# A change to a kernel

A Trainium2 kernel in raw Bass. Each change is traced through the code before it is run; then its result is given, and at the end why.

## The inputs

From the reference program:

~~~python
D_MODEL = 1024
BATCH = 1
SEQ = 1024
DEPTH = 2
CHUNK = 64
HEAD_DIM = 64
MIX_WIDTH = D_MODEL
H_A = 4
BAND_A = 9
REL_CLIP = 128
H_B = 4
KV_B = 2
WINDOW_B = 128
BAND_B = WINDOW_B // CHUNK
H_C = 4
DQK_C = HEAD_DIM // 2
DV_C = HEAD_DIM
H_D = 4
H_IDX = 4
D_IDX = 32
TOPK_MAX = 256
Q_BLOCK = 128
D_FF = 4 * D_MODEL
ROPE_THETA = 10000.0
LN_EPS = 1e-5
DEEPNORM_ALPHA = (2 * DEPTH) ** 0.25
DEEPNORM_BETA = (8 * DEPTH) ** -0.25
IN_SIZES = (
    H_A * HEAD_DIM, H_A * HEAD_DIM, H_A * HEAD_DIM,
    H_B * HEAD_DIM, KV_B * HEAD_DIM, KV_B * HEAD_DIM,
    H_C * 2 * DQK_C, H_C * 2 * DQK_C, H_C * DV_C,
    H_D * HEAD_DIM, HEAD_DIM, HEAD_DIM,
    H_IDX * D_IDX, D_IDX, H_IDX,
)
P_IN = sum(IN_SIZES)
kernel_name = "hybrid_chunk_causal_headgroups"
_drawn_inputs = setup_inputs
def setup_inputs(seed: int = 0) -> dict:
    key = jax.random.key(seed)
    ks = jax.random.split(key, 11)
    f32 = jnp.float32
    return {
        "x": jax.random.normal(ks[0], (BATCH, SEQ, D_MODEL), f32),
        "w_in": jax.random.normal(ks[1], (DEPTH, D_MODEL, P_IN), f32) * D_MODEL ** -0.5,
        "rel_bias": jax.random.normal(ks[2], (DEPTH, H_A, 2 * REL_CLIP + 1), f32) * 0.1,
        "sinks": jax.random.normal(ks[3], (DEPTH, H_B), f32) * 0.5,
        "diff_lambda": jax.random.normal(ks[4], (DEPTH, 4, DQK_C), f32) * 0.1,
        "diff_subln_g": 1.0 + 0.02 * jax.random.normal(ks[5], (DEPTH, DV_C), f32),
        "w_out": jax.random.normal(ks[6], (DEPTH, MIX_WIDTH, D_MODEL), f32) * (MIX_WIDTH ** -0.5 * DEEPNORM_BETA),
        "ln_g": 1.0 + 0.02 * jax.random.normal(ks[7], (DEPTH, 2, D_MODEL), f32),
        "ln_b": 0.02 * jax.random.normal(ks[8], (DEPTH, 2, D_MODEL), f32),
        "w_up": jax.random.normal(ks[9], (DEPTH, D_MODEL, D_FF), f32) * D_MODEL ** -0.5,
        "w_down": jax.random.normal(ks[10], (DEPTH, D_FF, D_MODEL), f32) * (D_FF ** -0.5 * DEEPNORM_BETA),
    }
def setup_inputs(seed=0):
    import zlib
    import numpy as np
    out = dict(_drawn_inputs(seed))
    spreads = {}
    factors = {'rel_bias': 32.944, 'sinks': 8.0, 'diff_lambda': 6.775, 'diff_subln_g': 8.0}
    for name, (base, spread) in spreads.items():
        noise = np.random.default_rng([zlib.crc32(name.encode()), seed]).standard_normal(out[name].shape)
        drawn = base * np.exp(spread * noise) if base else spread * noise
        out[name] = __import__('jax').numpy.asarray(drawn.astype(out[name].dtype))
    for name, factor in factors.items():
        out[name] = (out[name] * factor).astype(out[name].dtype)
    return out
~~~

## The kernel

This version passes the check below. Parts that the changes do not touch are left out, as marked.

~~~python
from contextlib import ExitStack
import numpy as np
import concourse.bass as bass
from concourse import mybir
F32 = mybir.dt.float32
F32R = mybir.dt.float32r
BF16 = mybir.dt.bfloat16
I32 = mybir.dt.int32
U8 = mybir.dt.uint8
ALU = mybir.AluOpType
ACT = mybir.ActivationFunctionType
AX_X = mybir.AxisListType.X
D_MODEL, SEQ, DEPTH, CHUNK, HD = 1024, 1024, 2, 64, 64
P = 128
TILES = SEQ // P
KT = D_MODEL // P
H = 4
D_FF = 4 * D_MODEL
BAND_A, REL_CLIP = 9, 128
TOPK = 256
H_IDX, D_IDX = 4, 32
DQK_C = 32
LN_EPS = 1e-5
ALPHA = (2 * DEPTH) ** 0.25
BIG = 1e30
W = 512
BLK = 256
A_Q, A_K, A_V = 0, 256, 512
B_Q, B_K, B_V = 768, 1024, 1152
C_Q, C_K, C_V = 1280, 1536, 1792
D_Q, D_K, D_V = 2048, 2304, 2368
I_Q, P_IN = 2432, 2596
N_ABC, N_D, N_I = D_Q, I_Q - D_Q, P_IN - I_Q
GROUPS = [(I_Q, P_IN), (D_Q, I_Q)] + [(W * j, W * j + W) for j in (2, 3, 1, 0)]
RING = 4
RAW_RING = 3
V_ROW = H * (HD + 1)
BAND_T = 5
A_W = BAND_T * P
B_W = 2 * P
FF_CHUNKS = D_FF // W
FIRST_SEL = TOPK // P
SEL = list(range(FIRST_SEL, TILES))
SEL_N = [P * (i + 1) for i in SEL]
SEL_AT = [sum(SEL_N[:j]) for j in range(len(SEL))]
NSEL = len(SEL)
BY_DVE, BY_ACT = [4, 3, 1], [5, 2, 0]
COL = {j: c for c, j in enumerate(BY_DVE + BY_ACT)}
TAKE_AFTER = {10: 2, 23: 3}
PARTS = [(0, None), (1, 0), (1, 1)] + [(g, None) for g in range(2, len(GROUPS))]
SLAB_OUT = KT * len(PARTS)
SLAB_UP0 = SLAB_OUT + 2 * 2 * KT
LAST = FF_CHUNKS - 1
N_SLABS = SLAB_UP0 + 2 * KT + 2 * KT * LAST + 2 * KT
BY_SCALAR = list(range(KT + RING, 3 * KT)) + list(range(SLAB_OUT + RING, SLAB_UP0)) + list(range(N_SLABS - 2 * KT, N_SLABS))
def slab_up(c):
    return SLAB_UP0 if c == 0 else SLAB_UP0 + 2 * KT * c
def hidden_place(n):
    c, b = divmod(n, 8)
    half, f = divmod(b, 4) if c == 0 else (b % 2, b // 2)
    return c, f, half
def down_place(n):
    c, b = divmod(n, 16)
    if c < LAST:
        return c, b // 8, b % 8, b % 8
    half, col, t = b // 8, b // 4 % 2, b % 4
    return c, col, 4 * half + t, 4 * col + t
def slab_down(c):
    return SLAB_UP0 + 2 * KT * (c + 1) + (KT if c < LAST else 0)
def turn_bank(n):
    return 2 * (n % 4) + 1 if n >= 40 else n % 4
# ... lines 72 to 84 left out
def _plan_releases():
    used, out, sums = 0, [], {}
    for start, n, name, tail in sorted(slab_runs()):
        assert start == len(out)
        for _ in range(n - len(tail)):
            used += 1
            out.append(("w_used", used))
        for events in tail:
            sums[name] = sums.get(name, 0) + events
            out.append((name, sums[name]))
    assert len(out) == N_SLABS
    return out
RELEASE = _plan_releases()
HEADS = [(kind, h) for kind in "CABD" for h in range(H)]
DV = HD
JOBS = [(hd, m) for hd in range(len(HEADS)) for m in range(2 if HEADS[hd][0] == "C" else 1)]
C_JOBS = 2 * H
SCALE = {"A": HD ** -0.5, "B": HD ** -0.5, "C": DQK_C ** -0.5, "D": HD ** -0.5}
SLOT = [0, 1, 0, 1] + [2, 0, 1] * 4
STACK_DMAS = {"C": 12, "A": 6, "B": 6, "D": 6}
STACK_SLAB = SLAB_OUT + RING
def slot_before(hd):
    return max([g for g in range(hd) if SLOT[g] == SLOT[hd]], default=None)
def stacked_count(hd):
    return 16 * sum(STACK_DMAS[HEADS[g][0]] for g in range(hd + 1) if SLOT[g] == SLOT[hd])
def far_queries(kind, kt):
    return min(TILES, kt + {"A": BAND_T, "B": 2}.get(kind, TILES))
def key_order(kind, half):
    if kind == "B":
        return (0, 2, 1, 3) if half == 0 else (4, 6, 3, 5, 7)
    if kind == "A" and half:
        return (4, 0, 1, 2, 3, 5, 6, 7)
    return range(4 * half + 4)
def _steps():
    for job, (hd, _) in enumerate(JOBS):
        kind = HEADS[hd][0]
        for half in range(2):
            keys = key_order(kind, half)
            for at, kt in enumerate(keys):
                yield (job, kt, max(kt, 4 * half), min(far_queries(kind, kt), 4 * half + 4), half,
                       at == 0, at == len(keys) - 1)
STEPS = list(_steps())
N_STEPS = len(STEPS)
FIRST_STEP = [min(n for n, z in enumerate(STEPS) if z[0] == j) for j in range(len(JOBS))] + [N_STEPS]
HALF_END = [n for n, z in enumerate(STEPS) if z[6]]
HALF_OF = {n: m for m, n in enumerate(HALF_END)}
LAG, TURN_LAG = 2, 5
LAST_STEPS = TURN_LAG + 1
def first_key(kind, i):
    return {"A": max(0, i - BAND_T + 1), "B": max(0, i - 1)}.get(kind, 0)
def pieces(job):
    kind = HEADS[JOBS[job][0]][0]
    for i in range(TILES):
        k0 = first_key(kind, i)
        cut = max(k0, i - 1) if kind == "A" else min(i + 1, k0 + 4)
        if k0 < cut:
            yield i, 0, k0, cut
        if cut <= i:
            yield i, 1 if k0 < cut else 0, cut, i + 1
PIECES = [list(pieces(j)) for j in range(len(JOBS))]
PIECE_BASE = [sum(len(z) for z in PIECES[:j]) for j in range(len(JOBS) + 1)]
def at_step(n):
    if n >= N_STEPS:
        return len(JOBS) - 1, n - FIRST_STEP[-2], N_STEPS - FIRST_STEP[-2]
    j = STEPS[n][0]
    return j, n - FIRST_STEP[j], FIRST_STEP[j + 1] - FIRST_STEP[j]
def pieces_at(n):
    j, g, total = at_step(n)
    if j + 1 >= len(JOBS) or g >= total:
        return []
    span, count = -(-total * 5 // 8), len(PIECES[j + 1])
    return [p for p in range(count) if p * span // count == g]
def max_turn_at(n):
    j, g, total = at_step(n)
    return j + 1 < len(JOBS) and g == -(-total * 5 // 8) + 1
PAIR_JOB = {1: 1}
for _p in range(2, len(HEADS) // 2):
    PAIR_JOB[_p] = max(j for j, z in enumerate(JOBS) if z[0] == 2 * _p - 2)
def pair_turn_at(n):
    j, g, _ = at_step(n)
    for p, job in PAIR_JOB.items():
        if job == j and 1 <= g <= 4:
            return p, g - 1
    return None
def build(nc, x_in, w_in, bias_in, sinks_in, lam_in, subln_in, w_out, ln_g, ln_b, w_up, w_down,
          ident_in, cs64_in, cs32_in, bmask_in, lam0_in, selc_in, bias_t_in, resid, out):
    with ExitStack() as ctx:
# ... lines 172 to 177 left out
        S = {n: ctx.enter_context(nc.semaphore(n)) for n in sem_names}
        w_loaded = [ctx.enter_context(nc.semaphore(f"w_loaded{j}")) for j in range(RAW_RING)]
        stacked = [ctx.enter_context(nc.semaphore(f"stacked{j}")) for j in range(3)]
        const_loaded = ctx.enter_context(nc.semaphore("const_loaded"))
        x_first = [ctx.enter_context(nc.semaphore(f"x_first{t}")) for t in range(TILES)]
        at = [nc.sbuf_base]
        def region(n):
            at[0] = -(-at[0] // 32) * 32
            at[0] += n
            return at[0] - n
        def tensor(name, shape, dtype, offset=None):
            size = int(np.prod(shape[1:])) * mybir.dt.size(dtype)
            return nc.alloc_sbuf_tensor_at(name, [P] + list(shape[1:]), dtype,
                                           offset=region(size) if offset is None else offset)
# ... lines 192 to 217 left out
        row = [BLK, BLK, V_ROW, BLK, BLK + 2, BLK, BLK, V_ROW]
# ... lines 219 to 243 left out
        assert score_bytes + 16 * SEQ <= 4 * SEQ * TILES + 512
        stacks = [[tensor(f"stack{s_}{j}", [P, SEQ], F32R, place + 4 * SEQ * j) for j in range(4)]
                  for s_, place in enumerate((X0 + score_bytes, V0, place[5]))]
        late1 = tensor("late1", [P, SEQ], F32, place[7])
# ... lines 248 to 291 left out
        rinv = tensor("rinv", [P, 4], F32)
        halves = tensor("halves", [P, 3 * CHUNK], F32R)
        first_half, second_half = halves[:, 0:P], halves[:, CHUNK:3 * CHUNK]
        minus_big = tensor("minus_big", [P, CHUNK], F32R)
        bn = tensor("bn", [P, TILES, 2, 6], F32)
        mv = tensor("mv", [P, TILES, 2], F32)
# ... lines 298 to 302 left out
        ps = ctx.enter_context(nc.psum_tensor("ps", [P, 8, W], F32))
        def block(c0, n, t0=0, nt=TILES):
            return raw[c0 // BLK][:, t0:t0 + nt, c0 % BLK:c0 % BLK + n]
        first = ctx.enter_context(ExitStack())
        blk = first.enter_context(nc.Block())
        @blk.sync
        def _(sp):
            sp.dma_start(const_raw[:, 0:P], ident_in).then_inc(const_loaded, 16)
            sp.dma_start(const_raw[:, P:5 * P], bmask_in).then_inc(const_loaded, 16)
            sp.dma_start(cs64[:], cs64_in).then_inc(const_loaded, 16)
            sp.dma_start(cs32[:], cs32_in).then_inc(const_loaded, 16)
            sp.dma_start(selc[:], selc_in).then_inc(const_loaded, 16)
            for t in range(TILES):
                sp.dma_start(x[:, t, :], x_in[0, P * t:P * t + P, :]).then_inc(x_first[t], 16)
            sp.wait_ge(const_loaded, 80)
        @blk.vector
        def _(dve):
            nc.vector.memset(zero[:], 0.0)
            nc.vector.memset(halves[:].bitcast(F32), 1.0).then_inc(S["chain"], 1)
            dve.wait_ge(S["chain"], 1)
            nc.vector.memset(halves[:, CHUNK:P].bitcast(F32), 0.0)
            dve.wait_ge(const_loaded, 80)
            nc.vector.tensor_copy(ident_r[:], const_raw[:, 0:P])
            nc.vector.tensor_copy(ident_bf[:], const_raw[:, 0:P])
            nc.vector.tensor_copy(bmask[:], const_raw[:, P:3 * P])
            nc.vector.tensor_copy(bmask_t[:], const_raw[:, 3 * P:5 * P])
            nc.vector.memset(minus_big[:].bitcast(F32), -float(2 ** 100)).then_inc(S["chain"], 1)
            dve.wait_ge(S["chain"], 2)
        first.close()
        for s in list(S.values()):
            nc.sync.sem_clear(s)
        nc.all_engine_barrier()
        layer = ctx.enter_context(nc.Fori(0, DEPTH))
        body = ExitStack()
        blk = body.enter_context(nc.Block())
        def of_layer(a):
            n = len(a.shape)
            names = " ".join("abcdef"[:n])
            return a[bass.ds(layer, 1)].rearrange(f"{names} -> ({names[:3]}) {names[4:]}")
# ... lines 342 to 357 left out
        def _(sp):
            for dst, src in ((sinks[:], sinks_in), (subln[:], subln_in), (lam0[:], lam0_in)):
                sp.dma_start(dst, src[bass.ds(layer, 1)].partition_broadcast(P).rearrange("p a b -> p (a b)")
                             ).then_inc(S["misc_loaded"], 16)
            sp.dma_start(lam4[:], lam_in[bass.ds(layer, 1)].partition_broadcast(P).rearrange(
                "p a b c -> p (a b) c")).then_inc(S["misc_loaded"], 16)
            def stack(hd):
                kind, h = HEADS[hd]
                tiles, earlier = stacks[SLOT[hd]], slot_before(hd)
                sp.wait_ge(S["qk_lo"], 4 * (hd // 2 + 1))
                if earlier is not None:
                    sp.wait_ge(S["st_ready"], FIRST_STEP[max(j for j, z in enumerate(JOBS) if z[0] == earlier) + 1])
                elif SLOT[hd] == 2:
                    sp.wait_ge(S["qk_ready"], 8)
                    sp.wait_ge(S["ones_set"], 5)
                r0 = HD * (h % 2)
                if kind == "C":
                    moves = [(tiles[2 * m + side], DQK_C * x, parts[x_part], r0 + DQK_C * m, DQK_C)
                             for m in range(2)
                             for side, parts, order in ((0, q_parts, (0, 1, 0)), (1, k_parts, (0, 0, 1)))
                             for x, x_part in enumerate(order)]
                else:
                    rk = {"A": r0, "B": HD * (h // 2), "D": 0}[kind]
                    moves = [(tiles[0], 0, q_parts[0], r0, HD), (tiles[0], HD, q_parts[1], r0, HD),
                             (tiles[1], 0, k_parts[0], rk, HD), (tiles[1], HD, k_parts[0], rk, HD),
                             (tiles[2], 0, q_parts[0], r0, HD), (tiles[3], 0, k_parts[1], rk, HD)]
                assert len(moves) == STACK_DMAS[kind]
                for dst, to, src, row, n in moves:
                    sp.dma_start(dst[to:to + n, :].bitcast(F32), src[row:row + n, :].bitcast(F32)
                                 ).then_inc(stacked[SLOT[hd]], 16)
            for n in range(N_SLABS):
                if n == STACK_SLAB:
                    for hd in range(len(HEADS)):
                        stack(hd)
                if n >= RAW_RING:
                    sp.wait_ge(S["w_lo"], n - RAW_RING + 1)
                src, k, a, b = slab_source(n)
                sp.dma_start(wraw[n % RAW_RING][:, 0:b - a],
                             src[bass.ds(layer, 1), P * k:P * k + P, a:b].rearrange("a p n -> (a p) n")
                             ).then_inc(w_loaded[n % RAW_RING], 16)
        @blk.gpsimd
        def _(pool):
            def ones_rows():
                pool.wait_ge(S["roped"], 1)
                pool.wait_ge(S["w_lo"], STACK_SLAB)
                for m, (slot, side) in enumerate(((0, 1), (0, 3), (1, 1), (1, 3))):
                    nc.gpsimd.memset(stacks[slot][side][96:97, :].bitcast(F32), 1.0).then_inc(S["ones_set"], 1)
                    pool.wait_ge(S["ones_set"], m + 1)
                pool.wait_ge(S["qk_ready"], 8)
                nc.gpsimd.memset(stacks[2][3][HD:HD + 1, :].bitcast(F32), 1.0).then_inc(S["ones_set"], 1)
                for slot, hd in ((0, 2), (1, 3)):
                    pool.wait_ge(S["ones_set"], 5 + slot)
                    pool.wait_ge(S["st_ready"], FIRST_STEP[2 * hd + 2])
                    nc.gpsimd.memset(stacks[slot][3][HD:HD + 1, :].bitcast(F32), 1.0).then_inc(S["ones_set"], 1)
                pool.wait_ge(S["ones_set"], 7)
            rounded = 0
            for n in range(N_SLABS):
                if n == STACK_SLAB:
                    ones_rows()
                _, _, a, b = slab_source(n)
                j, w, loaded = n % RING, b - a, wraw[n % RAW_RING][:, 0:b - a]
                pool.wait_ge(w_loaded[n % RAW_RING], 16 * (n // RAW_RING + 1))
                if n >= RING:
                    done, value = RELEASE[n - RING]
                    pool.wait_ge(S[done], value)
                if n in BY_SCALAR:
                    pool.wait_ge(S["w_hi_act"], BY_SCALAR.index(n) + 1)
                else:
                    rounded += 1
                    nc.gpsimd.tensor_copy(whi[j][:, 0:w], loaded).then_inc(S["w_hi"], 1)
                    pool.wait_ge(S["w_hi"], rounded)
                nc.gpsimd.tensor_tensor(wlo[j][:, 0:w], loaded, whi[j][:, 0:w].bitcast(F32),
                                        ALU.subtract).then_inc(S["w_lo"], 1)
        @blk.tensor
        def _(pe):
            mm = nc.tensor.matmul
            def turn_stream(cols, base, tiles=range(TILES), before=lambda t: None):
                for t in tiles:
                    for c in range(2):
                        n = base + 2 * t + c
# ... lines 438 to 446 left out
            def of_x(t, k):
                return x[:, t, P * k:P * k + P]
            def of_mix(t, k):
                return mix[:, k // 2, t, P * (k % 2):P * (k % 2) + P]
            def product(n0, w, hi, lo, bank_free, ready, tiles=range(TILES), bank0=0):
                for k in range(KT):
                    j = (n0 + k) % RING
                    pe.wait_ge(S["w_lo"], n0 + k + 1)
                    for m, t in enumerate(tiles):
                        if k == 0:
                            bank_free(bank0 + m)
                        o = ps[:, bank0 + m, 0:w]
                        a, b = hi[:, k, P * t:P * t + P], lo[:, k, P * t:P * t + P]
                        mm(o, a, whi[j][:, 0:w], start=(k == 0), stop=False)
                        mm(o, a, wlo[j][:, 0:w], start=False, stop=False)
                        last = mm(o, b, whi[j][:, 0:w], start=False, stop=(k == KT - 1))
                        if k == KT - 1:
                            last.then_inc(ready, 1)
# ... lines 465 to 468 left out
            def project(part):
                g, half = PARTS[part]
                def free(bank):
                    if half == 0:
                        pe.wait_ge(S["p_out"], bank + 1)
                    elif half == 1:
                        pe.wait_ge(S["p_out"], 8 + bank - 4 + 1)
                    elif g == 2:
                        pe.wait_ge(S["i_relu"], NSEL * H_IDX)
                    elif g > 2:
                        pe.wait_ge(S["p_out"], 8 * (g - 1) + bank + 1)
                a, b = GROUPS[g]
                tiles, bank0 = (range(TILES), 0) if half is None else (range(4 * half, 4 * half + 4), 4)
                product(KT * part, b - a, xhi, xlo, free, S["p_ready"], tiles, bank0)
            project(0)
            project(1)
# ... lines 485 to 497 left out
            for v in range(NSEL * H_IDX):
# ... lines 499 to 502 left out
                for c in range(0, n, W):
                    e = min(n, c + W)
                    last = mm(ps[:, bank + c // W, 0:e - c], iq[h][0:3 * D_IDX, P * i:P * i + P],
                              ik[0:3 * D_IDX, c:e], start=True, stop=True)
                last.then_inc(S["i_ready"], 1)
            for part in range(3, len(PARTS)):
# ... lines 509 to 519 left out
                for t in range(4):
                    tt, c = 4 * (j % 2) + t, q if j < 2 else k
                    src = raw_d[:, tt, c:c + P] if kind == "D" else raw[c // BLK][:, tt, c % BLK:c % BLK + P]
                    last = nc.tensor.transpose(ps[:, 4, P * t:P * t + P], src, ident)
                last.then_inc(S["qk_ready"], 1)
            def score(job, p):
                hd, m = JOBS[job]
                kind, h = HEADS[hd]
                i, _, ka, kb = PIECES[job][p]
                s_ = PIECE_BASE[job] + p
                if p == 0 and m == 0:
                    pe.wait_ge(stacked[SLOT[hd]], stacked_count(hd))
                if s_ >= 2:
                    pe.wait_ge(S["s_max"], s_ - 1)
                o = ps[:, s_ % 2, 0:P * (kb - ka)]
                masked = kb == i + 1 and (kind == "C" or (kind == "D" and i < FIRST_SEL))
                at_q, at_k = slice(P * i, P * i + P), slice(P * ka, P * kb)
                tiles = stacks[SLOT[hd]]
                if kind == "C":
                    q, k = tiles[2 * m:2 * m + 2]
                    last = mm(o, q[0:3 * DQK_C, at_q], k[0:3 * DQK_C, at_k], start=True, stop=not masked)
                else:
                    mm(o, tiles[0][:, at_q], tiles[1][:, at_k], start=True, stop=False)
                    last = mm(o, tiles[2][0:HD, at_q], tiles[3][0:HD, at_k], start=False, stop=not masked)
                if masked:
                    n = P * (kb - ka)
                    last = mm(o[:, n - CHUNK:n], first_half[0:1, :], minus_big[0:1, :], start=False, stop=True)
                last.then_inc(S["s_ready"], 1)
            def turn_max(job):
                pe.wait_ge(S["m_ready"], job + 1)
                pe.wait_ge(S["qk_lo"], 4 * (1 + max([0] + [p for p in PAIR_JOB if PAIR_JOB[p] < job])))
                if job:
                    pe.wait_ge(S["m_copied"], job)
                nc.tensor.transpose(ps[0:TILES, 4, 0:P], mr[:, job % 2, :].bitcast(F32), ident).then_inc(S["m_turned"], 1)
            def score_t(n):
                job, kt, a, b, _, _, _ = STEPS[n]
                hd, m = JOBS[job]
                kind, h = HEADS[hd]
                if n == FIRST_STEP[job]:
                    pe.wait_ge(S["m_row"], 16 * (job + 1))
                    pe.wait_ge(S["ones_set"], max(4, min(7, hd + 1)))
                    if kind == "A":
                        pe.wait_ge(S["bias_t_ready"], 1)
                    if kind == "D":
                        pe.wait_ge(S["masks_ready"], NSEL)
                if n >= 2:
                    pe.wait_ge(S["p_done"], n - 1)
                o = ps[:, 2 + n % 2, 0:P * (b - a)]
                at_k, at_q = slice(P * kt, P * kt + P), slice(P * a, P * b)
                tiles = stacks[SLOT[hd]]
                def to(i, c0=0, c1=P):
                    return o[:, P * (i - a) + c0:P * (i - a) + c1]
                if kind == "C":
                    q, k = tiles[2 * m:2 * m + 2]
                    last = mm(o, k[0:97, at_k], q[0:97, at_q], start=True, stop=a > kt)
                else:
                    mm(o, tiles[1][:, at_k], tiles[0][:, at_q], start=True, stop=False)
                    last = mm(o, tiles[3][0:HD + 1, at_k], tiles[2][0:HD + 1, at_q], start=False,
                              stop=kind == "A" and a > kt + 1 and b <= kt + BAND_T - 1)
                if kind == "A":
                    end = min(b, kt + 2)
                    if a < end:
                        near = slice(P * (a - kt), P * (end - kt))
                        mm(o[:, 0:P * (end - a)], ident_r[:], bias_hi[:, h, near], start=False, stop=False)
                        last = mm(o[:, 0:P * (end - a)], ident_r[:], bias_lo[:, h, near], start=False,
                                  stop=b <= kt + BAND_T - 1)
                    if b == kt + BAND_T:
                        last = mm(to(b - 1, CHUNK, P), first_half[0:1, :], minus_big[0:1, :], start=False, stop=True)
                if kind == "B":
                    last = mm(o, ident_bf[:], bmask_t[:, P * (a - kt):P * (b - kt)], start=False, stop=True)
                if kind == "C" and a == kt or kind == "D" and a == kt and kt < FIRST_SEL:
                    last = mm(to(kt, 0, CHUNK), second_half[0:1, :], minus_big[0:1, :], start=False,
                              stop=kind == "C" or b <= FIRST_SEL)
                if kind == "D":
                    for i in range(max(a, FIRST_SEL), b):
                        c = 2 * SEL_AT[i - FIRST_SEL] + P * kt
                        last = mm(to(i), selmask[:, c:c + P], ident_bf[:], start=False, stop=i == b - 1)
                last.then_inc(S["st_ready"], 1)
            def values(kind, h, kt):
                if kind == "D":
                    return raw_d[:, kt, D_V - D_Q:N_D + 1]
                return {"A": v_a, "B": v_b, "C": v_c}[kind][:, kt, h // 2 if kind == "B" else h, :]
            def pv(n):
                job, kt, a, b, half, fresh, end = STEPS[n]
                kind, h = HEADS[JOBS[job][0]]
                turn = 2 * job + half
                pe.wait_ge(S["p_done"], n + 1)
                if turn >= 2:
                    pe.wait_ge(S["o_evac"], turn - 1)
                mm(ps[0:HD + 1, 5 + turn % 2, P * (a - 4 * half):P * (b - 4 * half)], values(kind, h, kt),
                   probT[n % 4][:, 0:P * (b - a)], start=fresh, stop=end).then_inc(S["pv_done"], 1)
            def turn_out(turn):
                pe.wait_ge(S["o_evac"], turn + 1)
                if turn:
                    pe.wait_ge(S["o_out"], turn)
                for t in range(4):
                    last = nc.tensor.transpose(ps[:, 7, 65 * t:65 * t + 65], oe[turn % 2][0:65, P * t:P * t + P],
                                               ident[0:65, 0:65])
                last.then_inc(S["o_turned"], 1)
# ... lines 619 to 641 left out
            for half in range(2):
                for k in range(KT):
                    for g in range(2):
# ... lines 645 to 647 left out
                        for b in range(4):
# ... lines 649 to 651 left out
                            hi, lo = mhi[:, k, P * t:P * t + P], mlo[:, k, P * t:P * t + P]
                            mm(ps[:, bank, :], hi, whi[j][:], start=(k == 0), stop=False)
                            mm(ps[:, bank, :], hi, wlo[j][:], start=False, stop=False)
                            last = mm(ps[:, bank, :], lo, whi[j][:], start=False, stop=(k == KT - 1))
                            if k == KT - 1:
                                last.then_inc(S["o_ready"], 1)
# ... lines 658 to 662 left out
            pe.wait_ge(S["t_lo"], 40)
            def up(c, halves=(0, 1)):
                for k in range(KT):
                    n = slab_up(c) + k + (KT * halves[0] if c == 0 else 0)
                    j = n % RING
                    pe.wait_ge(S["w_lo"], n + 1)
                    for f in range(4):
                        for half in halves:
                            b = 2 * f + half
                            if k == 0 and c == 1:
# ... lines 673 to 676 left out
                            wh, wl = whi[j][:, P * f:P * f + P], wlo[j][:, P * f:P * f + P]
                            mm(ps[:, b, :], wh, xhi[:, k, tok], start=(k == 0), stop=False)
                            mm(ps[:, b, :], wh, xlo[:, k, tok], start=False, stop=False)
                            last = mm(ps[:, b, :], wl, xhi[:, k, tok], start=False, stop=(k == KT - 1))
# ... lines 681 to 733 left out
        def _(act):
            def split_hi(dst, base, groups=range(16)):
                for n in groups:
                    t, c = divmod(n, 2)
                    act.wait_ge(S["t_ready"], base + n + 1)
                    nc.scalar.activation(dst[:, 4 * c:4 * c + 4, P * t:P * t + P],
                                         ps[:, turn_bank(base + n), :].rearrange("p (j q) -> p j q", j=4),
                                         ACT.Copy).then_inc(S["t_hi"], 1)
            def weights_hi(slabs):
                for n in slabs:
                    done, value = RELEASE[n - RING]
                    act.wait_ge(w_loaded[n % RAW_RING], 16 * (n // RAW_RING + 1))
                    act.wait_ge(S[done], value)
                    act.wait_ge(S["w_lo"], n - RING + 1)
                    _, _, a, b = slab_source(n)
                    nc.scalar.activation(whi[n % RING][:, 0:b - a], wraw[n % RAW_RING][:, 0:b - a], ACT.Copy
                                         ).then_inc(S["w_hi_act"], 1)
            def take_projection(g, tiles=range(TILES)):
                a, b = GROUPS[g]
                for t in tiles:
# ... lines 754 to 790 left out
            for h in range(H_IDX + 1):
                act.wait_ge(S["ik_lo"], 2 if h < H_IDX else 4)
                for j, part in enumerate((0, 1, 0) if h < H_IDX else (0, 0, 1)):
                    dst, src, row = (iq[h], iq_parts[part], D_IDX * h) if h < H_IDX else (ik, ik_parts[part], 0)
                    act.dma_start(dst[D_IDX * j:D_IDX * j + D_IDX, :].bitcast(F32),
                                  src[row:row + D_IDX, :].bitcast(F32)).then_inc(S["i_stacked"], 16)
            weights_hi(range(2 * KT + RING, 3 * KT))
            take_projection(1, range(4, TILES))
# ... lines 799 to 824 left out
            def take_turn(p, j):
                act.wait_ge(S["qk_ready"], 4 * p + j + 1)
                if j == 0 and p >= 1:
                    for hd in (2 * p - 2, 2 * p - 1):
                        act.wait_ge(stacked[SLOT[hd]], stacked_count(hd))
                dst = (q_parts if j < 2 else k_parts)[0][:, W * (j % 2):W * (j % 2) + W]
                nc.scalar.activation(dst, ps[:, 4, :], ACT.Copy).then_inc(S["qk_hi"], 1)
            def take_max(job):
                hd, m = JOBS[job]
                kind, h = HEADS[hd]
                act.wait_ge(S["m_turned"], job + 1)
                if job:
                    act.wait_ge(S["m_row"], 16 * job)
                nc.scalar.activation(mT[0:TILES, :], ps[0:TILES, 4, 0:P], ACT.Copy).then_inc(S["m_copied"], 1)
                if kind == "B":
                    if h >= 2:
                        act.wait_ge(S["o_out"], 2 * job - 2)
                    nc.scalar.activation(es[:, h % 2, :], mr[:, job % 2, :].bitcast(F32), ACT.Exp, bias=sinks[:, h:h + 1],
                                         scale=SCALE["B"]).then_inc(S["es_ready"], 1)
                act.wait_ge(S["m_copied"], job + 1)
                row = stacks[SLOT[hd]][2 * m][96:97, :] if kind == "C" else stacks[SLOT[hd]][2][HD:HD + 1, :]
                act.dma_start(row.bitcast(F32), mT[0:TILES, :].bitcast(F32)).then_inc(S["m_row"], 16)
            def exponent(n):
                job, kt, a, b, _, _, _ = STEPS[n]
                act.wait_ge(S["st_ready"], n + 1)
                if n >= 4:
                    act.wait_ge(S["pv_done"], n - 3)
                nc.scalar.activation(probT[n % 4][:, 0:P * (b - a)], ps[:, 2 + n % 2, 0:P * (b - a)], ACT.Exp,
                                     scale=SCALE[HEADS[JOBS[job][0]][0]]).then_inc(S["p_done"], 1)
            def evacuate(turn):
                act.wait_ge(S["pv_done"], HALF_END[turn] + 1)
                if turn >= 2:
                    act.wait_ge(S["o_turned"], turn - 1)
                nc.scalar.activation(oe[turn % 2][0:65, :], ps[0:65, 5 + turn % 2, :], ACT.Copy).then_inc(S["o_evac"], 1)
# ... lines 859 to 870 left out
            def load_norm(j):
                for dst, src in ((gain, ln_g), (shift, ln_b)):
                    act.dma_start(dst[:], of_layer(src)[j:j + 1, :].partition_broadcast(P).rearrange(
                        "p a d -> p (a d)")).then_inc(S["gb_loaded"], 16)
# ... lines 875 to 880 left out
            def relu(n):
                act.wait_ge(S["u_ready"], n + 1)
                if n >= 4:
                    act.wait_ge(S["u_lo"], n - 3)
                _, f, half = hidden_place(n)
                nc.scalar.activation(hidden[n % 4][:], ps[:, 2 * f + half, :], ACT.Relu).then_inc(S["u_relu"], 1)
            def hidden_hi(n):
                c, f, half = hidden_place(n)
                act.wait_ge(S["u_square"], n + 1)
                nc.scalar.activation(hhi[c % 2][:, f, W * half:W * half + W], hidden[n % 4][:],
                                     ACT.Copy).then_inc(S["u_hi"], 1)
            def take_hidden(first, n):
                for m in range(first, first + n):
                    relu(m)
                    if m > first:
                        hidden_hi(m - 1)
                hidden_hi(first + n - 1)
# ... lines 898 to 907 left out
            act.wait_ge(S["stored"], 16 * TILES)
        @blk.vector
        def _(dve):
            v_ = nc.vector
            steps = [0]
            def then(ins):
                steps[0] += 1
                ins.then_inc(S["chain"], 1)
                dve.wait_ge(S["chain"], steps[0])
            def then_next_but_one(ins):
                steps[0] += 1
                ins.then_inc(S["chain"], 1)
                dve.wait_ge(S["chain"], steps[0] - 1)
            def rsqrt(v, n, a, b, ib):
                then(v_.tensor_scalar(ib[:, 0:n], v.bitcast(I32), 1, None, ALU.arith_shift_right))
                then(v_.tensor_scalar(a.bitcast(I32), ib[:, 0:n], -1.0, 1597463007.0, ALU.mult, ALU.add))
                for _ in range(4):
                    then(v_.tensor_tensor(b, a, a, ALU.mult))
                    then(v_.tensor_tensor(b, b, v, ALU.mult))
                    then(v_.tensor_scalar(b, b, -0.5, 1.5, ALU.mult, ALU.add))
                    then(v_.tensor_tensor(a, a, b, ALU.mult))
            def split_lo(dst, hi, base, groups=range(16)):
                for n in groups:
                    t, c = divmod(n, 2)
                    dve.wait_ge(S["t_hi"], base + n + 1)
                    at_ = (slice(None), slice(4 * c, 4 * c + 4), slice(P * t, P * t + P))
                    v_.tensor_tensor(dst[at_], ps[:, turn_bank(base + n), :].rearrange("p (j q) -> p j q", j=4),
                                     hi[at_].bitcast(F32), ALU.subtract).then_inc(S["t_lo"], 1)
# ... lines 936 to 989 left out
            def seg(j):
                return scores[:, SEL_AT[j]:SEL_AT[j] + SEL_N[j]]
            def compare(j, threshold, op, total):
                c = COL[j]
                return v_.tensor_scalar(compared[:, c % 2, 0:SEL_N[j]], seg(j), threshold, 0.0, op,
                                        ALU.add, accum_out=total[:, c:c + 1])
            for j in COL:
                then_next_but_one(compare(j, 0.0, ALU.is_ge, count))
            dve.wait_ge(S["chain"], steps[0])
            then(v_.tensor_scalar(sgn[:], count[:], float(TOPK), None, ALU.is_ge))
            then(v_.tensor_tensor(rank[:], sgn[:], selc[:, 0, :], ALU.mult))
# ... lines 1001 to 1010 left out
            for bit in range(30, -1, -1):
                for j in BY_DVE:
                    then_next_but_one(compare(j, cand[:, COL[j]:COL[j] + 1].bitcast(F32), ALU.is_ge, count))
                v_.tensor_scalar(cand2[:], cand[:], (1 << bit) >> 1, None, ALU.bitwise_xor)
                dve.wait_ge(S["chain"], steps[0])
                dve.wait_ge(S["k_counted"], 3 * (31 - bit))
                then(v_.tensor_tensor(flip[:], count[:], limit[:], ALU.is_lt))
# ... lines 1018 to 1024 left out
            for j in BY_ACT:
                then_next_but_one(compare(j, cand2[:, COL[j]:COL[j] + 1].bitcast(F32), ALU.is_ge, count))
            dve.wait_ge(S["chain"], steps[0])
            then(v_.tensor_tensor(flip[:, 3:6], count[:, 3:6], rank[:, 3:6], ALU.is_ge))
            then(v_.tensor_tensor(cand[:, 3:6], cand[:, 3:6], flip[:, 3:6], ALU.add))
# ... lines 1030 to 1037 left out
            def above():
                for j in COL:
                    then(compare(j, thr[:, COL[j]:COL[j] + 1], ALU.is_gt, count2))
                then(v_.tensor_scalar(count2[:], count2[:], -1.0, float(TOPK), ALU.mult, ALU.add))
            def select(j):
                n, c = SEL_N[j], COL[j]
                eq, run = late1[:, 0:n], late2[:, 0:n]
                then(v_.tensor_scalar(eq, seg(j), thr[:, c:c + 1], None, ALU.is_equal))
                then(v_.tensor_tensor_scan(run, eq, eq, 0.0, ALU.add, ALU.max))
                then(v_.scalar_tensor_tensor(out=eq, in0=run, scalar=count2[:, c:c + 1], in1=eq,
                                             op0=ALU.is_le, op1=ALU.mult))
                then(v_.scalar_tensor_tensor(out=eq, in0=seg(j), scalar=thr[:, c:c + 1], in1=eq,
                                             op0=ALU.is_gt, op1=ALU.add))
                mask = selmask[:, 2 * SEL_AT[j]:2 * SEL_AT[j] + n]
                v_.tensor_scalar(mask, eq, -1.0, BIG, ALU.add, ALU.mult).then_inc(S["masks_ready"], 1)
                dve.wait_ge(S["masks_ready"], j + 1)
            def scale_bias(h):
                then(v_.tensor_scalar(bias_a[:, h], bias_a[:, h], far[:, h:h + 1], HD ** 0.5, ALU.subtract, ALU.mult))
                v_.memset(bias_a[0:CHUNK, h, 2 * P - CHUNK:2 * P], -BIG)
            def turn_bias():
                for h in range(H):
                    then(v_.tensor_scalar(bias_raw[:, h], bias_raw[:, h], far[:, h:h + 1], HD ** 0.5,
                                          ALU.subtract, ALU.mult))
                then(v_.memset(bias_raw[CHUNK:P, :, 0:CHUNK], -float(2 ** 100)))
                then(v_.tensor_copy(bias_hi[:], bias_raw[:]))
                v_.tensor_tensor(bias_lo[:], bias_raw[:], bias_hi[:].bitcast(F32), ALU.subtract
                                 ).then_inc(S["bias_t_ready"], 1)
            def largest(job, p):
# ... lines 1066 to 1081 left out
                v_.tensor_tensor_reduce(
                    out=junk[kind == "D"][:, W * (s_ % 2):W * (s_ % 2) + n], in0=ps[:, s_ % 2, 0:n], in1=add, scale=-SCALE[kind],
                    scalar=nsinks[:, h:h + 1] if kind == "B" else 3e38,
                    op0=ALU.add, op1=ALU.min, accum_out=nm[:, job % 2, c, i:i + 1]).then_inc(S["s_max"], 1)
            def row_max(job):
                kind = HEADS[JOBS[job][0]][0]
                first = min([i for i, c, _, _ in PIECES[job] if c == 1], default=TILES)
                dve.wait_ge(S["s_max"], PIECE_BASE[job + 1])
                a, b = nm[:, job % 2, 0, :], nm[:, job % 2, 1, :]
                if first < TILES:
                    then(v_.tensor_tensor(a[:, first:TILES], a[:, first:TILES], b[:, first:TILES], ALU.min))
                v_.tensor_scalar(mr[:, job % 2, :], a, 1.0 / SCALE[kind], None, ALU.mult).then_inc(S["m_ready"], 1)
# ... lines 1094 to 1114 left out
            def square_c(t0):
                o = mix[:, 2, t0:t0 + 4, :]
                then(v_.tensor_tensor(squares[:], o, o, ALU.mult))
                then(v_.tensor_reduce(ms[:, 4 * t0:4 * t0 + 16].rearrange("p (t h) -> p t h", t=4),
                                      squares[:].rearrange("p t (h d) -> p t h d", d=HD), AX_X, ALU.add))
            def norm_c(t0):
                o = mix[:, 2, t0:t0 + 4, :].rearrange("p t (h d) -> p t h d", d=HD)
                shape = (P, 4, H, HD)
                sc = rs1[:, 4 * t0:4 * t0 + 16].rearrange("p (t h) -> p t h", t=4).unsqueeze(3)
                then(v_.tensor_tensor(o, o, sc.broadcast_to(shape), ALU.mult))
                then(v_.tensor_tensor(o, o, subln[:].unsqueeze(1).unsqueeze(1).broadcast_to(shape), ALU.mult))
            def take_lo(p, j):
                at_ = (slice(None), slice(W * (j % 2), W * (j % 2) + W))
                hi, lo = q_parts if j < 2 else k_parts
                dve.wait_ge(S["qk_hi"], 4 * p + j + 1)
                v_.tensor_tensor(lo[at_], ps[:, 4, :], hi[at_].bitcast(F32), ALU.subtract).then_inc(S["qk_lo"], 1)
# ... lines 1131 to 1190 left out
            def statistics(t, col):
                v_.bn_stats(bn[:, t, col, :], x[:, t, W * col:W * col + W]).then_inc(S["halves"], 1)
            def sum_out(half):
                for n in range(8 * half, 8 * half + 8):
                    g, t = n // 4 % 2, 4 * half + n % 4
                    dve.wait_ge(S["o_ready"], n + 1)
                    xs = x[:, t, W * g:W * g + W]
                    v_.scalar_tensor_tensor(out=xs, in0=xs, scalar=ALPHA, in1=ps[:, n % 8, :],
                                            op0=ALU.mult, op1=ALU.add).then_inc(S["o_sum"], 1)
                    if n > 8 * half:
                        dve.wait_ge(S["o_sum"], n)
                        statistics(4 * half + (n - 1) % 4, (n - 1) // 4 % 2)
                dve.wait_ge(S["o_sum"], 8 * half + 8)
                statistics(4 * half + 3, 1)
            def norm(t0, halves):
                dve.wait_ge(S["halves"], halves)
                for t in range(t0, t0 + 4):
                    ins = v_.bn_aggr(mv[:, t, :], bn[:, t, :, :])
# ... lines 1209 to 1224 left out
            def square(n):
                dve.wait_ge(S["u_relu"], n + 1)
                v_.tensor_tensor(hidden[n % 4][:], hidden[n % 4][:], hidden[n % 4][:], ALU.mult
                                 ).then_inc(S["u_square"], 1)
            def hidden_lo(n):
                c, f, half = hidden_place(n)
                at_ = (slice(None), f, slice(W * half, W * half + W))
                dve.wait_ge(S["u_hi"], n + 1)
                v_.tensor_tensor(hlo[c % 2][at_], hidden[n % 4][:], hhi[c % 2][at_].bitcast(F32),
                                 ALU.subtract).then_inc(S["u_lo"], 1)
            def take_hidden(first, n):
                for m in range(first, first + n):
                    square(m)
                    if m > first:
                        hidden_lo(m - 1)
                hidden_lo(first + n - 1)
# ... lines 1241 to 1271 left out
    def cs(dim):
        inv = np.float32(10000.0) ** (-np.arange(0, dim, 2, dtype=np.float32) / np.float32(dim))
        ang = (np.arange(SEQ, dtype=np.float32)[:, None] * inv[None, :].astype(np.float32)).astype(np.float32)
        both = np.stack([np.cos(ang), np.sin(ang)]).astype(np.float32)
        return np.ascontiguousarray(both.reshape(2, TILES, P, dim // 2).transpose(2, 0, 1, 3))
# ... lines 1277 to 1292 left out
def kernel(x, w_in, rel_bias, sinks, diff_lambda, diff_subln_g, w_out, ln_g, ln_b, w_up, w_down):
# ... lines 1294 to 1309 left out
    aps = [nc.dram_tensor(n, a.shape, mybir.dt.from_np(a.dtype), kind="ExternalInput").ap()
           for n, a in arrays.items()]
    resid = nc.dram_tensor("resid", (SEQ, D_MODEL), F32).ap()
    out = nc.dram_tensor("out_x", (1, SEQ, D_MODEL), F32, kind="ExternalOutput").ap()
# ... lines 1314 to 1317 left out
~~~

## The check

Each version is built for the chip and then run in the instruction-level simulator with its race detector on. The run must end, and the outputs must be finite and agree with the reference within bounds. A version can fail by a data race, a semaphore race, a deadlock, NaN or inf, wrong values, a read of memory that it has not written, or a refusal by the build. The simulator fills memory that was never written with NaN and refuses most reads of bytes that still belong to an earlier tile.

## Change 1, to the kernel above

~~~diff
--- before.py
+++ after.py
@@ -318,9 +318,10 @@
         @blk.vector
         def _(dve):
             nc.vector.memset(zero[:], 0.0)
-            nc.vector.memset(halves[:].bitcast(F32), 1.0).then_inc(S["chain"], 1)
+            nc.vector.memset(halves[:].bitcast(F32), 0.0).then_inc(S["chain"], 1)
             dve.wait_ge(S["chain"], 1)
-            nc.vector.memset(halves[:, CHUNK:P].bitcast(F32), 0.0)
+            nc.vector.memset(halves[0:1, 0:CHUNK].bitcast(F32), 1.0)
+            nc.vector.memset(halves[0:1, P:P + CHUNK].bitcast(F32), 1.0)
             dve.wait_ge(const_loaded, 80)
             nc.vector.tensor_copy(ident_r[:], const_raw[:, 0:P])
             nc.vector.tensor_copy(ident_bf[:], const_raw[:, 0:P])
@@ -369,7 +370,7 @@
                     sp.wait_ge(S["st_ready"], FIRST_STEP[max(j for j, z in enumerate(JOBS) if z[0] == earlier) + 1])
                 elif SLOT[hd] == 2:
                     sp.wait_ge(S["qk_ready"], 8)
-                    sp.wait_ge(S["ones_set"], 5)
+                    sp.wait_ge(S["ones_set"], 6)
                 r0 = HD * (h % 2)
                 if kind == "C":
                     moves = [(tiles[2 * m + side], DQK_C * x, parts[x_part], r0 + DQK_C * m, DQK_C)
@@ -404,12 +405,14 @@
                     nc.gpsimd.memset(stacks[slot][side][96:97, :].bitcast(F32), 1.0).then_inc(S["ones_set"], 1)
                     pool.wait_ge(S["ones_set"], m + 1)
                 pool.wait_ge(S["qk_ready"], 8)
-                nc.gpsimd.memset(stacks[2][3][HD:HD + 1, :].bitcast(F32), 1.0).then_inc(S["ones_set"], 1)
+                nc.gpsimd.memset(stacks[2][3][HD:96, :].bitcast(F32), 0.0).then_inc(S["ones_set"], 1)
+                pool.wait_ge(S["ones_set"], 5)
+                nc.gpsimd.memset(stacks[2][3][96:97, :].bitcast(F32), 1.0).then_inc(S["ones_set"], 1)
                 for slot, hd in ((0, 2), (1, 3)):
-                    pool.wait_ge(S["ones_set"], 5 + slot)
+                    pool.wait_ge(S["ones_set"], 6 + slot)
                     pool.wait_ge(S["st_ready"], FIRST_STEP[2 * hd + 2])
-                    nc.gpsimd.memset(stacks[slot][3][HD:HD + 1, :].bitcast(F32), 1.0).then_inc(S["ones_set"], 1)
-                pool.wait_ge(S["ones_set"], 7)
+                    nc.gpsimd.memset(stacks[slot][3][HD:96, :].bitcast(F32), 0.0).then_inc(S["ones_set"], 1)
+                pool.wait_ge(S["ones_set"], 8)
             rounded = 0
             for n in range(N_SLABS):
                 if n == STACK_SLAB:
@@ -529,6 +532,7 @@
                 s_ = PIECE_BASE[job] + p
                 if p == 0 and m == 0:
                     pe.wait_ge(stacked[SLOT[hd]], stacked_count(hd))
+                    pe.wait_ge(S["ones_set"], max(4, min(8, hd + 2)))
                 if s_ >= 2:
                     pe.wait_ge(S["s_max"], s_ - 1)
                 o = ps[:, s_ % 2, 0:P * (kb - ka)]
@@ -540,10 +544,10 @@
                     last = mm(o, q[0:3 * DQK_C, at_q], k[0:3 * DQK_C, at_k], start=True, stop=not masked)
                 else:
                     mm(o, tiles[0][:, at_q], tiles[1][:, at_k], start=True, stop=False)
-                    last = mm(o, tiles[2][0:HD, at_q], tiles[3][0:HD, at_k], start=False, stop=not masked)
+                    last = mm(o, tiles[2][0:96, at_q], tiles[3][0:96, at_k], start=False, stop=not masked)
                 if masked:
                     n = P * (kb - ka)
-                    last = mm(o[:, n - CHUNK:n], first_half[0:1, :], minus_big[0:1, :], start=False, stop=True)
+                    last = mm(o[:, n - CHUNK:n], first_half, minus_big[:], start=False, stop=True)
                 last.then_inc(S["s_ready"], 1)
             def turn_max(job):
                 pe.wait_ge(S["m_ready"], job + 1)
@@ -557,7 +561,6 @@
                 kind, h = HEADS[hd]
                 if n == FIRST_STEP[job]:
                     pe.wait_ge(S["m_row"], 16 * (job + 1))
-                    pe.wait_ge(S["ones_set"], max(4, min(7, hd + 1)))
                     if kind == "A":
                         pe.wait_ge(S["bias_t_ready"], 1)
                     if kind == "D":
@@ -574,7 +577,7 @@
                     last = mm(o, k[0:97, at_k], q[0:97, at_q], start=True, stop=a > kt)
                 else:
                     mm(o, tiles[1][:, at_k], tiles[0][:, at_q], start=True, stop=False)
-                    last = mm(o, tiles[3][0:HD + 1, at_k], tiles[2][0:HD + 1, at_q], start=False,
+                    last = mm(o, tiles[3][0:97, at_k], tiles[2][0:97, at_q], start=False,
                               stop=kind == "A" and a > kt + 1 and b <= kt + BAND_T - 1)
                 if kind == "A":
                     end = min(b, kt + 2)
@@ -584,11 +587,11 @@
                         last = mm(o[:, 0:P * (end - a)], ident_r[:], bias_lo[:, h, near], start=False,
                                   stop=b <= kt + BAND_T - 1)
                     if b == kt + BAND_T:
-                        last = mm(to(b - 1, CHUNK, P), first_half[0:1, :], minus_big[0:1, :], start=False, stop=True)
+                        last = mm(to(b - 1, CHUNK, P), first_half, minus_big[:], start=False, stop=True)
                 if kind == "B":
                     last = mm(o, ident_bf[:], bmask_t[:, P * (a - kt):P * (b - kt)], start=False, stop=True)
                 if kind == "C" and a == kt or kind == "D" and a == kt and kt < FIRST_SEL:
-                    last = mm(to(kt, 0, CHUNK), second_half[0:1, :], minus_big[0:1, :], start=False,
+                    last = mm(to(kt, 0, CHUNK), second_half, minus_big[:], start=False,
                               stop=kind == "C" or b <= FIRST_SEL)
                 if kind == "D":
                     for i in range(max(a, FIRST_SEL), b):
@@ -842,7 +845,7 @@
                     nc.scalar.activation(es[:, h % 2, :], mr[:, job % 2, :].bitcast(F32), ACT.Exp, bias=sinks[:, h:h + 1],
                                          scale=SCALE["B"]).then_inc(S["es_ready"], 1)
                 act.wait_ge(S["m_copied"], job + 1)
-                row = stacks[SLOT[hd]][2 * m][96:97, :] if kind == "C" else stacks[SLOT[hd]][2][HD:HD + 1, :]
+                row = stacks[SLOT[hd]][2 * m if kind == "C" else 2][96:97, :]
                 act.dma_start(row.bitcast(F32), mT[0:TILES, :].bitcast(F32)).then_inc(S["m_row"], 16)
             def exponent(n):
                 job, kt, a, b, _, _, _ = STEPS[n]
~~~

### Trace

1. The hunks in order.
 - Setup, vector queue: `halves` [128, 192] is zeroed, then `halves[0:1, 0:CHUNK]` and `halves[0:1, P:P + CHUNK]` are set to one.
 - `stack`: the first slot-2 wait on `ones_set` goes 5 to 6.
 - `ones_rows`: in slot 2, rows 64 to 95 of `stacks[2][3]` become 0 and row 96 becomes 1. In slots 0 and 1, rows 64 to 95 of tile 3 become 0 instead of row 64 becoming 1. The total goes 7 to 8.
 - `score`: a new wait on `ones_set`; the contraction goes 64 to 96; the mask product uses all 128 partitions.
 - `score_t`: the `ones_set` wait is removed; the contraction goes 65 to 97; its two mask products use 128 partitions.
 - `take_max`: the maximum row moves from partition 64 to 96 for kinds A, B and D.

2. Mask operands. `first_half` is columns 0 to 127 and `second_half` is columns 64 to 191. Row 0 holds ones in 0 to 63, zeros in 64 to 127, ones in 128 to 191. So `first_half` row 0 is ones then zeros, and `second_half` row 0 is zeros then ones, as in the old row 0. Rows 1 to 127 are zero. `minus_big` is [128, 64], set on all partitions to -2^100, so the full product is 1 * -2^100 plus 127 terms of 0 * -2^100. Every term is finite and the result equals the old one. Shapes: 128 x 128 stationary, 128 x 64 moving, output `o[:, n - CHUNK:n]` of 64 columns. That is legal.

3. Are the new memsets ordered? The whole-tensor memset increments `chain` and `dve.wait_ge(S["chain"], 1)` follows, so the overlapping writes are ordered. The two row memsets touch disjoint columns. They carry no increment, but the block closes and `nc.all_engine_barrier()` stands before the first reader. `chain` still receives exactly two increments, matching the wait for 2. The bitcasts are 4-byte to 4-byte.

4. `ones_set` by hand. Four memsets give 1 to 4, each followed by a wait. After `qk_ready` 8 the zero memset gives 5, `pool.wait_ge(S["ones_set"], 5)` holds, and row 96 gives 6. The loop with slot 0 waits for 6 and gives 7; with slot 1 it waits for 7 and gives 8. The final wait is 8. Each increment follows a wait for the one before it, so no wait can be met by different increments. Memset starts are 64 with 32 partitions and 96 with one.

5. Who needs which value? `max(4, min(8, hd + 2))`: hd 0 to 2 give 4, hd 3 gives 5, hd 4 gives 6, hd 5 gives 7, hd 6 and later give 8. SLOT is 0,1,0,1,2,0,1,2,... . hd 4 is the first user of slot 2 and needs 6. hd 5 is the first non-C user of slot 0 and needs 7. hd 6 is the first of slot 1 and needs 8. All agree.

6. Can the earlier wait deadlock? The scores of a job are issued during the job before it, by `pieces_at`; the prologue that serves job 0 is left out.
 - hd 0 needs 4, which depends on `roped` 1 and `w_lo` at `STACK_SLAB`; neither printed wait depends on a score.
 - hd 3 is jobs 6 and 7, scored from job 5. It needs 5, so `qk_ready` 8, which pair 1 gives in job 1 (`PAIR_JOB = {1: 1}`).
 - hd 4 is job 8, scored in job 7; 6 needs nothing more.
 - hd 5 is job 9, scored in job 8. Value 7 needs `st_ready` at `FIRST_STEP[6]`, reached at the end of job 5.
 - hd 6 is job 10, scored in job 9. Value 8 needs `FIRST_STEP[8]`, the end of job 7.

 Every dependency lies at least one job behind. The sync queue's wait for 6 stands before hd 4, after hd 0 to 3 are stacked, and Pool reaches 6 from `qk_ready` 8. No cycle closes.

7. Does removing the wait in `score_t` leave a gap? The m=0 score of the same head is issued earlier on the tensor queue, and the wait there holds that queue. For a C head, m=1 follows m=0. Rows 96 of tiles 1 and 3 in slots 0 and 1 are covered by value 4.

8. Is row 96 of tile 3 still one for A, B and D in slots 0 and 1? `ones_rows` sets it for (0,3) and (1,3). C moves write three runs of 32 rows, 0 to 95; later moves write 0 to 63; the new memset writes 64 to 95. Nothing printed overwrites 96. In slot 2 it comes from the sixth increment. In `score_t` row 96 contributes 1 times the maximum, as row 64 did.

9. Do rows 64 to 95 of tile 2 hold finite values? Zeros in tile 3 cancel only finite data; NaN would survive.
 - Slots 0 and 1: C moves with m=1, side 0 fill `tiles[2]` rows 0 to 95 for hd 2 and hd 3. The score waits for `stacked_count`, which includes them.
 - Slot 2: no stack move writes rows 64 to 95 of `stacks[2][2]`. The tensor is at `place[5] + 4 * SEQ * 2`, 8192 bytes past block 5. `row[5]` is 256, so a block of 8 tiles takes 256 * 4 * 8 = 8192 bytes; `row[6]` is also 256. If the places are consecutive (the lines that set `place` are left out), the bytes are `raw[6]`, columns 1536 to 1791, which is C_K. The projection fills it on all 128 partitions with finite tokens, and the transposes of pairs 0 and 1 read it.

 The values are finite and were written under the raw name; the simulator marks bytes that were never written, and these were.

10. Races on those bytes. The tensor engine itself read `raw[6]` in the pair transposes before any score of hd 4, so projection and rope writes are already ordered before it. Pool's memset of `stacks[2][3]` waits for `qk_ready` 8, which covers both C pairs. The row-96 DMA of hd 4 follows `m_turned`, issued in job 7.

11. Pool's memset of slot 0 rows 64 to 95 against C readers: it waits for `st_ready` at `FIRST_STEP[6]`, so hd 2's last transposed score (job 5) is complete. The Trainium skill states that matmuls start and complete in program order, so the earlier `score` reads are complete too. Slot 1 uses `FIRST_STEP[8]`, the end of hd 3. The stack DMA of hd 5 writes rows 0 to 63 of tile 3, disjoint from the memset.

12. The moved maximum row. For hd 5 the DMA writes row 96 of slot 0's `tiles[2]`, last read by job 5. `take_max` waits for `m_turned` 10, issued in job 8, after those reads. For hd 8 in the same slot, hd 5 is job 9 and the DMA comes from job 11. Meanwhile `score` reads rows 0 to 95 only, so the DMA does not meet it. `score_t` waits for `m_row` at 16 * (job + 1).

13. Second layer: `ones_rows` repeats inside the loop, C moves refill rows 64 to 95, and the projection refills `raw[6]`. The semaphore reset at the loop end is among left-out lines; `ones_set` is already in `S`, and only its total changes.

14. Weighing. No printed line shows a fault. The riskiest new access is `tiles[2][0:96, at_q]` in slot 2, reading stale rows 64 to 95; it is closed by `row[6]` being a full C_K block written on every partition, and by the zeros of `stacks[2][3][HD:96, :]` awaited through `ones_set` 6. The remaining risk is the unseen `place`. The forecast is that the version will pass.

Verdict before the run: it passes the check (chance of passing: 90 in 100).

### Result

The version read memory that it had not written, or went out of bounds.

~~~text
RuntimeError: Attempt to read data for sbuf tensor stack22_124 (id: 81) accessed memory that's potentially conflicting with
  - raw6_75 (line 190, 
~~~

## Trying a fix

The message refuses a read through `stack22`, conflicting with `raw6`. Line 190, after `raw6`, probably gives that tensor's allocation; the text is cut there. By `stack{s_}{j}`, `stack22` is `stacks[2][2]`, 8192 bytes past `place[5]`; likely these bytes are `raw[6]`. For hd 4, the first user of slot 2, the moves write rows 0 to 63 and `take_max` writes row 96. The change's contraction over `tiles[2][0:96, at_q]` also reads rows 64 to 95, which still belong to `raw6`. Step 9 saw this missing write but accepted the old projection data. The rows need a write under the new name after `qk_ready` 8 and before that score; Pool's slot-2 setup supplies both orders. `score_t`'s 97-row read needs the same write. Slots 0 and 1 get theirs from C moves.

~~~diff
--- before.py
+++ after.py
@@ -371,5 +371,5 @@
                 elif SLOT[hd] == 2:
                     sp.wait_ge(S["qk_ready"], 8)
-                    sp.wait_ge(S["ones_set"], 6)
+                    sp.wait_ge(S["ones_set"], 7)
                 r0 = HD * (h % 2)
                 if kind == "C":
@@ -408,10 +408,12 @@
                 nc.gpsimd.memset(stacks[2][3][HD:96, :].bitcast(F32), 0.0).then_inc(S["ones_set"], 1)
                 pool.wait_ge(S["ones_set"], 5)
+                nc.gpsimd.memset(stacks[2][2][HD:96, :].bitcast(F32), 0.0).then_inc(S["ones_set"], 1)
+                pool.wait_ge(S["ones_set"], 6)
                 nc.gpsimd.memset(stacks[2][3][96:97, :].bitcast(F32), 1.0).then_inc(S["ones_set"], 1)
                 for slot, hd in ((0, 2), (1, 3)):
-                    pool.wait_ge(S["ones_set"], 6 + slot)
+                    pool.wait_ge(S["ones_set"], 7 + slot)
                     pool.wait_ge(S["st_ready"], FIRST_STEP[2 * hd + 2])
                     nc.gpsimd.memset(stacks[slot][3][HD:96, :].bitcast(F32), 0.0).then_inc(S["ones_set"], 1)
-                pool.wait_ge(S["ones_set"], 8)
+                pool.wait_ge(S["ones_set"], 9)
             rounded = 0
             for n in range(N_SLABS):
@@ -533,5 +535,5 @@
                 if p == 0 and m == 0:
                     pe.wait_ge(stacked[SLOT[hd]], stacked_count(hd))
-                    pe.wait_ge(S["ones_set"], max(4, min(8, hd + 2)))
+                    pe.wait_ge(S["ones_set"], max(4, min(9, hd + 3)))
                 if s_ >= 2:
                     pe.wait_ge(S["s_max"], s_ - 1)
~~~

Every row of `stacks[2][2]` from 0 to 96 is now written under its own name before use. Slot 2 finishes at count 7, slots 0 and 1 at 8 and 9; heads 4, 5 and 6 wait for exactly these. Head 2 now waits for 5, which needs only `qk_ready` 8 from job 1, so no cycle arises. No space is added. The remaining risk is another refused read or an ordering in unseen lines; passing is likely. Chance of passing: 88 in 100.

The patched version passed the check.

The pass shows that writing rows 64 to 95 of `stacks[2][2]` under their own name removes the refusal; it does not prove what lies in the left-out `place` lines, and the patched version was not run on a chip. This is a cure. It gives up some slack: hd 2 and hd 3 wait for 5 and 6 where 4 would do. "needs only `qk_ready` 8" is false: value 5 also follows `roped` 1 and `w_lo` at `STACK_SLAB`.

## Why change 1 failed

The rule is in the check's statement: most reads through a new tensor of bytes that still belong to an earlier one are refused, this matmul's among them, whatever the bytes hold. Before the change the second product of kinds A, B and D stopped at 64 rows in `score` and at 65 in `score_t`. The moves wrote rows 0 to 63 of both operands; row 64 was the maximum row in tile 2 and Pool's row of ones in tile 3.

On a chip the old bytes would likely be finite projected C_K values times zeros in `stacks[2][3]`, adding nothing, so only the checker objects (not run).

The trace in hindsight. Step 9 found the exact place, then closed it with "The values are finite and were written under the raw name; the simulator marks bytes that were never written, and these were". That used one half of the stated check and dropped the other, the refusal of bytes that still belong to an earlier tile. Having been written under the old name is the very condition refused.

Step 14 repeated the error by naming this read the riskiest and closing it with the written C_K block and the zeros of the other operand, which bear on the value and not on ownership. Step 10 orders the projection's writes before the read, which is likewise beside the point. The counts in steps 4 and 5 and the mask products in step 2 hold on recount.

To carry over. When a matmul's contraction is widened over padding rows, list for each slot and for both operands who writes every new row under that tensor's name. Zeros in the other operand do not make a read of another tensor's leftover bytes acceptable to this check.
